# A change to a kernel

A Trainium2 kernel in Tile. Each change is traced through the code before it is run; then its result is given, and at the end why.

## The inputs

From the reference program:

~~~python
D_MODEL = 1024
BATCH = 1
SEQ = 1024
DEPTH = 2
GRID_W = 64
CTX_LEN = 256
EPS = 1e-6
ROPE_THETA = 10000.0
N_MOD = 6
GROUP_W = D_MODEL // 4
CONV_W = GROUP_W
CONV_KSIZE = 31
GLA_HEADS = GROUP_W // 64
GLA_DV = 64
GLA_DK = 32
GLA_RANK = 16
GLA_TAU = 16.0
ATT_HEADS = GROUP_W // 64
ATT_KV_HEADS = ATT_HEADS // 2
ATT_DH = 64
RET_HEADS = GROUP_W // 64
RET_DV = 64
RET_DK = 32
CHUNK = 64
Q_BLOCK = 128
D_FF = 4 * D_MODEL
IN_SPLITS = (CONV_W, CONV_W,
             GLA_HEADS * GLA_DK, GLA_HEADS * GLA_DK, GLA_HEADS * GLA_DV, GLA_HEADS * GLA_DV, GLA_RANK,
             ATT_HEADS * ATT_DH, ATT_KV_HEADS * ATT_DH, ATT_KV_HEADS * ATT_DH,
             RET_HEADS * RET_DK, RET_HEADS * RET_DK, RET_HEADS * RET_DV, RET_HEADS * RET_DV)
P_IN = sum(IN_SPLITS)
MIX_W = CONV_W + GLA_HEADS * GLA_DV + ATT_HEADS * ATT_DH + RET_HEADS * RET_DV
kernel_name = 'hybrid_parallel_groups_prefix_ctx_dit'
_first_inputs = setup_inputs
_narrow_inputs = setup_inputs
~~~

The reference program's inputs, by name, type and shape:

~~~text
x: float32 [1, 1024, 1024]
c: float32 [1, 1024]
ctx: float32 [1, 256, 1024]
c_ctx: float32 [1024]
w_mod: float32 [2, 1024, 6144]
b_mod: float32 [2, 6144]
norm1_g: float32 [2, 1024]
norm2_g: float32 [2, 1024]
w_in: float32 [2, 1024, 2576]
conv_w_dw: float32 [2, 31, 256]
conv_b_dw: float32 [2, 256]
conv_ln_g: float32 [2, 256]
conv_ln_b: float32 [2, 256]
conv_w_pw: float32 [2, 256, 256]
conv_b_pw: float32 [2, 256]
gla_w_a_f: float32 [2, 16, 128]
gla_b_a_f: float32 [2, 128]
gla_w_a_b: float32 [2, 16, 128]
gla_b_a_b: float32 [2, 128]
gla_norm_g: float32 [2, 4, 64]
att_q_norm_g: float32 [2, 64]
att_k_norm_g: float32 [2, 64]
ret_norm_g: float32 [2, 4, 64]
w_out: float32 [2, 1024, 1024]
w_up: float32 [2, 1024, 4096]
w_down: float32 [2, 4096, 1024]
final_norm_g: float32 [1024]
~~~

## The kernel

This version passes the check below. Parts that the changes do not touch are left out, as marked.

~~~python
from contextlib import ExitStack
import numpy as np
import concourse.bass as bass
import concourse.tile as tile
from concourse import mybir
F32 = mybir.dt.float32
F32R = mybir.dt.float32r
I32 = mybir.dt.int32
AF = mybir.ActivationFunctionType
ALU = mybir.AluOpType
AX = mybir.AxisListType
D = 1024
KD = 8
NCTX = 256
NLAT = 1024
NT = NCTX + NLAT
NTILE = NT // 128
CT = NCTX // 128
FF = 4096
P_IN = 2576
EPS = 1e-6
FC = 256
SLAB = 1056
TOK = [(0, 256), (256, 512), (768, 512)]
C_CONV, C_GLA, C_GLAZ, C_GATE_R, C_ATT, C_RET, C_GATE_G = 0, 512, 1280, 1024, 1296, 1808, 2320
def _consts():
    p = np.arange(128)
    parts = {}
# ... lines 29 to 40 left out
    hp = lg[p // 32][:, None]
# ... lines 42 to 48 left out
    for nm, hd in (("ret", 32), ("att", 64)):
# ... lines 50 to 58 left out
    return np.ascontiguousarray(np.concatenate(list(parts.values()), axis=1).astype(np.float32)), off
CST, OFF = _consts()
VROWS = {}
# ... lines 62 to 64 left out
    VROWS[_n] = (_o, _c)
# ... lines 66 to 71 left out
    def get(self, name, side="left", bufs=1, **kw):
        cm = self.tc.tile_pool(name=name, bufs=bufs, side=side, **kw)
        self.open[name] = cm
        return cm.__enter__()
    def close(self, *names):
        for n in names:
            self.open.pop(n).__exit__(None, None, None)
def build(tc, a, cst, out, dbg=None):
    nc = tc.nc
    pools = Pools(tc)
    PS = bass.MemoryType.PSUM
    dbg = dbg or {}
    cpool = pools.get("cpool")
# ... lines 85 to 87 left out
    def bank():
        return psp.tile([128, 512], F32, tag="bank", name="bank")
# ... lines 90 to 94 left out
    ones = cpool.tile([128, 128], F32, name="ones")
    nc.gpsimd.memset(ones, 1.0)
    eps = cpool.tile([128, 1], F32, name="eps")
    nc.gpsimd.memset(eps, EPS)
    xdram = dram.tile([128, KD, NT], F32, name="xdram")
# ... lines 100 to 112 stand in the diff
            mm(ps, lh, rh, i == 0, False)
            mm(ps, lh, rl, False, False)
            mm(ps, ll, rh, False, i == n - 1)
    W = {}
# ... lines 117 to 121 left out
    def load_slab(src, k, n):
        st = W["p"].tile([128, SLAB], F32, tag="wst", name="wst", bufs=W["st"])
        if isinstance(src, list):
            o = 0
            v = st[:, :k * n].rearrange("p (k n) -> p k n", k=k)
            for s, w in src:
                nc.sync.dma_start(out=v[:, :, o:o + w], in_=s)
                o += w
        else:
            nc.sync.dma_start(out=st[:, :k * n].rearrange("p (k n) -> p k n", k=k), in_=src)
        hi = W["p"].tile([128, SLAB], F32R, tag="whi", name="whi")
        lo = W["p"].tile([128, SLAB], F32R, tag="wlo", name="wlo")
        split(hi[:, :k * n], lo[:, :k * n], st[:, :k * n])
        return (hi[:, :k * n].rearrange("p (k n) -> p k n", k=k), lo[:, :k * n].rearrange("p (k n) -> p k n", k=k))
    vecs = []
# ... lines 137 to 143 stand in the diff
    with tc.tile_pool(name="init", bufs=2) as ip:
        r = ip.tile([16, 128], F32, tag="rc", name="rc")
        nc.sync.dma_start(out=r[0:8, :], in_=a["c"].rearrange("o (k p) -> (o k) p", p=128))
# ... lines 147 to 153 stand in the diff
                src = a[n] if n == "final_norm_g" else a[n][l]
                if n in ("gla_norm_g", "ret_norm_g"):
                    src = src.rearrange("(c h) d -> c (h d)", c=2)
                else:
                    src = src.rearrange("(c p) -> c p", p=128)
# ... lines 159 to 170 left out
            nc.sync.dma_start(out=wa[l][16:17, 128:256], in_=a["gla_b_a_b"][l:l + 1, :])
    def vec(l, name, i=0):
        o, _ = VROWS[name]
# ... lines 174 to 192 stand in the diff
                                    vec(l, ("norm1_g", "norm2_g")[which], k), op0=ALU.add, op1=ALU.mult)
    def act_tiles():
        r = []
        for t, (o, n) in enumerate(TOK):
            hi = actp.tile([128, KD, n], F32R, tag=f"ahi{t}", name=f"ahi{t}")
            lo = actp.tile([128, KD, n], F32R, tag=f"alo{t}", name=f"alo{t}")
            r.append((hi, lo))
        return r
    def rstd_bcast(pool, xt, n):
        acc = pool.tile([128, 512], F32, tag="nacc", name="nacc", bufs=1)
        nc.scalar.activation(acc[:, :n], xt[:, 0, :], AF.Square)
# ... lines 204 to 214 stand in the diff
        seg = 1 if t == 0 else 0
        r = rstd_bcast(pool, xt, n)
        hi, lo = dst
        for k in range(KD):
            s = pool.tile([128, 512], F32, tag="nsq", name="nsq", bufs=2)
            nc.vector.scalar_tensor_tensor(s[:, :n], xt[:, k, :], msc1[l][:, which, k, seg:seg + 1], r[:, :n],
                                           op0=ALU.mult, op1=ALU.mult)
            sh = mod(l, 3 * which, k, seg)
            nc.scalar.activation(hi[:, k, :], s[:, :n], AF.Identity, bias=sh)
            nc.vector.scalar_tensor_tensor(lo[:, k, :], s[:, :n], sh, hi[:, k, :].bitcast(F32),
                                           op0=ALU.add, op1=ALU.subtract)
    def new_x():
# ... lines 227 to 264 stand in the diff
        convp = pools.get("convp")
        u = convp.tile([128, 2, 1325], F32, name="u")
        for half in range(2):
# ... lines 268 to 294 stand in the diff
            uo = 15 if t == 0 else o + 30
# ... lines 296 to 321 stand in the diff
            yv = yacc[:, half, c_lo:c_lo + wtot]
            for tap in range(31):
                uv = u[:, half, c_lo + tap:c_lo + tap + wtot]
                wv = wdw[l][:, 2 * tap + half:2 * tap + half + 1]
                if tap == 0:
# ... lines 327 to 343 stand in the diff
                nc.sync.dma_start(out=attraw[i, :, 256:512], in_=st[:, 256:512])
            else:
# ... lines 346 to 352 stand in the diff
            t = 0 if i < 2 else (1 if i < 6 else 2)
            return y[t], i * 128 - TOK[t][0]
        mp = pools.get("mp", side="right", bufs=2)
        mc = {}
        for nm in ("maskf", "maskb", "tri", "ind", "retm", "blk", "retqf", "retqb", "retkd", "retdec", "cosret", "sinret"):
# ... lines 358 to 362 left out
        abuf = {}
        for nm in ("f", "b"):
# ... lines 365 to 368 left out
        gkv = mp.tile([128, NTILE, 2, 64], F32, name="gkv", bufs=1)
        gdec = mp.tile([128, NTILE, 2, 2], F32, name="gdec", bufs=1)
        gsf = mp.tile([128, 64], F32, name="gsf", bufs=1)
        gsb = mp.tile([128, 64], F32, name="gsb", bufs=1)
        rq = mp.tile([128, NTILE, 128], F32, name="rq", bufs=1)
        rkv = mp.tile([128, NTILE, 64], F32, name="rkv", bufs=1)
# ... lines 375 to 411 stand in the diff
                    mm3(b[:, 0:256], [(whi[:, k, ds], wlo[:, k, ds], shi[:, k, :], slo[:, k, :]) for k in range(2)])
                    hi, lo = y[t]
                    bp = vec(l, "conv_b_pw", d)
# ... lines 415 to 420 stand in the diff
            if first:
                src = part
# ... lines 423 to 440 stand in the diff
            (hi, lo), c0 = ytile(i)
# ... lines 442 to 447 stand in the diff
            q, k, v, z = rawt[:, 0:128], rawt[:, 128:256], rawt[:, 256:512], rawt[:, 512:528]
            b = bank()
            tr(b[0:16, 0:128], z)
# ... lines 451 to 490 stand in the diff
                    tr(b[:, 256 + d_ * 128:256 + (d_ + 1) * 128], en[:, d_, :])
# ... lines 492 to 523 stand in the diff
                bo = bank()
                qe = mp.tile([128, 4, 128], F32, tag="gqeb", name="gqe2")
                nc.gpsimd.tensor_tensor(qe, gq[:, i, :][:, None, :].to_broadcast([128, 4, 128]), blkb, op=ALU.mult)
            for c in (1, 0):
                cs = slice(64 * c, 64 * c + 64)
                zero = first and c == 1
                if need_o and not zero:
                    for h_ in range(4):
                        mm(bo[cs, h_ * 64:(h_ + 1) * 64], qe[:, h_, cs], gsb, True, True)
                if zero:
                    if need_o:
                        nc.vector.memset(bo[cs, 0:256], 0.0)
                    nc.vector.tensor_copy(gsb, gkv[:, i, c, :])
# ... lines 537 to 553 stand in the diff
                sb = mc["sinret"][:, j * 16:(j + 1) * 16][:, None, None, :].to_broadcast([128, 8, 2, 16])
                nc.vector.tensor_tensor(t1, xv, cb, op=ALU.mult)
                nc.gpsimd.tensor_tensor(t2, xv, sb, op=ALU.mult)
                rv = rp.rearrange("p (h t d) -> p h t d", t=2, d=16)
                nc.vector.tensor_tensor(rv[:, :, 0, :], t1[:, :, 0, :], t2[:, :, 1, :], op=ALU.subtract)
# ... lines 559 to 574 stand in the diff
                tr(b[:, 128:256], k)
                kt = mp.tile([128, 128], F32, tag="rkt", name="rkt")
                nc.scalar.copy(kt, b[:, 128:256])
                nc.scalar.copy(rq[:, i, :], b[:, 0:128])
# ... lines 579 to 599 stand in the diff
                bo = bank()
                if not first:
                    qe = mp.tile([128, 4, 128], F32, tag="rqe", name="rqe2")
                    nc.gpsimd.tensor_tensor(qe, rq[:, i, :][:, None, :].to_broadcast([128, 4, 128]),
                                            mc["retqb"].rearrange("p (h c) -> p h c", h=4), op=ALU.mult)
                    for h_ in range(4):
                        mm(bo[:, h_ * 64:(h_ + 1) * 64], qe[:, h_, :], rsb, True, True)
            if first:
                nc.vector.tensor_copy(rsb, rkv[:, i, :])
# ... lines 609 to 629 stand in the diff
        nc.sync.dma_start(out=sina.rearrange("p a b -> p (a b)"), in_=cslice("sinatt"))
        gain = ap_.tile([128, 6, 64], F32, name="gain", bufs=1)
        for h_ in range(6):
            src = a["att_q_norm_g" if h_ < 4 else "att_k_norm_g"][l:l + 1, :]
# ... lines 634 to 643 left out
        def att_prep(i):
# ... lines 645 to 648 left out
            nc.sync.dma_start(out=rw[:, h0 * 64:384], in_=attraw[i, :, h0 * 64:384])
            nc.sync.dma_start(out=ve[:, i, :, 64:128], in_=attraw[i, :, 384:512].rearrange("p (h d) -> p h d", h=2))
            xv = rw.rearrange("p (h d) -> p h d", d=64)[:, h0:6, :]
            sq = ap_.tile([128, 6, 64], F32, tag="asq", name="asq")
# ... lines 653 to 660 stand in the diff
                j = i - CT
                t1 = ap_.tile([128, 6, 2, 32], F32, tag="at1", name="at1")
                t2 = ap_.tile([128, 6, 2, 32], F32, tag="at2", name="at2")
# ... lines 664 to 710 left out
        def att_main(t, h_):
# ... lines 712 to 720 left out
            vo = 64 if h_ % 2 == 0 else 0
            for j in kts:
                js = slice(j * 128, (j + 1) * 128)
                bs = bank()
# ... lines 725 to 750 stand in the diff
                o, n = TOK[t]
                nc.sync.dma_start(out=dbg["y"][0][:, :, o:o + n], in_=y[t][0].bitcast(F32))
                nc.sync.dma_start(out=dbg["y"][1][:, :, o:o + n], in_=y[t][1].bitcast(F32))
        open_w()
        xp, xt = new_x()
# ... lines 756 to 759 left out
        np_ = pools.get("nrm")
# ... lines 761 to 776 left out
        hp = pools.get("hp", bufs=2)
# ... lines 778 to 799 left out
        def down(c, t):
            n = TOK[t][1]
            seg = 1 if t == 0 else 0
            if t == tts[0]:
                wd[c] = [load_slab(w_dn[:, c * NF + f:c * NF + f + 1, :], 1, 1024) for f in range(NF)]
            hh, hl = hid.pop((c, t))
            for d in range(8):
                ds = slice(d * 128, (d + 1) * 128)
# ... lines 808 to 818 stand in the diff
                o, n = TOK[t]
# ... lines 820 to 825 stand in the diff
                if t > 0:
                    nc.sync.dma_start(out=xdram[:, :, TOK[t][0]:TOK[t][0] + TOK[t][1]], in_=xt[t])
            pools.close("nrm", "xp")
# ... lines 829 to 869 left out
~~~

## The check

Each version is built for the chip and then run in the instruction-level simulator with its race detector on. The run must end, and the outputs must be finite and agree with the reference within bounds. A version can fail by a data race, a semaphore race, a deadlock, NaN or inf, wrong values, a read of memory that it has not written, or a refusal by the build. The simulator fills memory that was never written with NaN and refuses most reads of bytes that still belong to an earlier tile. Tile gives a tile its slot at its first write; tiles of one tag take their slots in the order in which the code first writes them, while other ready work may be reordered; a deadlock over slots is found when the kernel is built.

## Change 1, to the kernel above

~~~diff
--- before.py
+++ after.py
@@ -100,13 +100,28 @@
     attraw = dram.tile([NTILE, 128, 512], F32, name="attraw")
     retraw = dram.tile([NTILE, 128, 512], F32, name="retraw")
     gatedr = dram.tile([128, 4, NT], F32, name="gatedr")
+    sets = {"silu": "silu_and_others", "exp": "natural_log_exp_and_others"}
+    cur = {"set": None, "users": [], "load": None}
+    def act(out_, in_, func, want=None, **kw):
+        if want is not None and want != cur["set"]:
+            ld = nc.scalar.preload_act_table_set(sets[want]).ins
+            for u_ in cur["users"]:
+                after_(ld, u_)
+            cur.update(set=want, users=[], load=ld)
+        i_ = nc.scalar.activation(out_, in_, func, **kw).ins
+        if want is not None:
+            after_(i_, cur["load"])
+            cur["users"].append(i_)
+    def after_(after, before):
+        tc.add_manual_dep(after, before.name, mybir.DependencyInfo(mybir.DependencyClass.NoSync, mybir.DependencyReason.DATA),
+                          reason="table")
     def split(hi, lo, src):
         nc.scalar.copy(hi, src)
         nc.vector.tensor_tensor(lo, src, hi.bitcast(F32), op=ALU.subtract)
     def tr(ps, src, n=128):
         nc.tensor.transpose(ps, src, ident[:n, :n])
-    def mm(ps, lhsT, rhs, start, stop, free=False):
-        nc.tensor.matmul(ps, lhsT=lhsT, rhs=rhs, start=start, stop=stop, skip_group_check=free)
+    def mm(ps, lhsT, rhs, start, stop):
+        nc.tensor.matmul(ps, lhsT=lhsT, rhs=rhs, start=start, stop=stop)
     def mm3(ps, pairs):
         n = len(pairs)
         for i, (lh, ll, rh, rl) in enumerate(pairs):
@@ -137,7 +152,8 @@
     for l in range(2):
         vecs.append(cpool.tile([128, NV], F32, name=f"vec{l}"))
     wdw = [cpool.tile([128, 62], F32, name=f"wdw{l}") for l in range(2)]
-    scT = cpool.tile([128, KD, 2], F32, name="scT")
+    scT = cpool.tile([128, KD, 32], F32, name="scT")
+    nc.vector.memset(scT, 0.0)
     wa = [cpool.tile([17, 256], F32, name=f"wa{l}") for l in range(2)]
     mods = [cpool.tile([128, 48, 2], F32, name=f"mods{l}") for l in range(2)]
     msc1 = [cpool.tile([128, 2, KD, 2], F32, name=f"msc{l}") for l in range(2)]
@@ -147,7 +163,7 @@
         nc.sync.dma_start(out=r[8:16, :], in_=a["c_ctx"].rearrange("(k p) -> k p", p=128))
         b = bank()
         tr(b[:, 0:16], r, 16)
-        nc.scalar.activation(scT.rearrange("p k c -> p c k"), b[:, 0:16].rearrange("p (c k) -> p c k", c=2), AF.Silu)
+        act(scT[:, :, 0:2].rearrange("p k c -> p c k"), b[:, 0:16].rearrange("p (c k) -> p c k", c=2), AF.Silu, "silu")
         for l in range(2):
             r = ip.tile([NV, 128], F32, tag="rv", name="rv")
             for n, (o, c) in VROWS.items():
@@ -174,19 +190,46 @@
         return vecs[l][:, o + i:o + i + 1]
     def mod(l, which, k, seg):
         return mods[l][:, which * 8 + k, seg:seg + 1]
-    def emit_mods(l, pool, js, width=2):
-        wm = a["w_mod"][l].rearrange("(k p) n -> p k n", p=128)
-        for j0 in js:
-            st = pool.tile([128, KD, 128 * width], F32, tag="wm", name="wm", bufs=3)
-            nc.sync.dma_start(out=st, in_=wm[:, :, j0 * 128:(j0 + width) * 128])
-            b = bank()
-            for j in range(width):
+    def emit_mods(l, pool, parts):
+        o, _ = VROWS["b_mod"]
+        for p in parts:
+            for hf in range(2):
+                acc = bank()
                 for k in range(KD):
-                    mm(b[:, 2 * j:2 * j + 2], st[:, k, j * 128:(j + 1) * 128], scT[:, k, :], k == 0, k == KD - 1)
-            o, _ = VROWS["b_mod"]
-            nc.vector.tensor_tensor(
-                mods[l][:, j0:j0 + width, :], b[:, 0:2 * width].rearrange("p (j c) -> p j c", c=2),
-                vecs[l][:, o + j0:o + j0 + width].unsqueeze(2).to_broadcast([128, width, 2]), op=ALU.add)
+                    st = pool.tile([128, 4, 256], F32, tag="wm", name="wm", bufs=2)
+                    src = a["w_mod"][l][k * 128:(k + 1) * 128, p * 2048:(p + 1) * 2048].rearrange("r (q n) -> r q n", q=4)
+                    nc.gpsimd.dma_start(out=st, in_=src[:, :, hf * 256:(hf + 1) * 256])
+                    for q in range(4):
+                        mm(acc[32 * q:32 * q + 32, 0:256], scT[:, k, :], st[:, q, :], k == 0, k == KD - 1)
+                    yield
+                ev = pool.tile([128, 256], F32, tag="wme", name="wme", bufs=1)
+                nc.vector.tensor_copy(ev, acc[:, 0:256])
+                b = bank()
+                for j in range(2):
+                    tr(b[:, j * 128:(j + 1) * 128], ev[:, j * 128:(j + 1) * 128])
+                mv = mods[l][:, p * 16:(p + 1) * 16, :].rearrange("p (q f j) c -> p q f j c", q=4, f=2)[:, :, hf]
+                bv = vecs[l][:, o + p * 16:o + (p + 1) * 16].rearrange("p (q f j) -> p q f j", q=4, f=2)[:, :, hf]
+                nc.vector.tensor_tensor(mv, b[:, 0:256].rearrange("p (j q x) -> p q j x", j=2, q=4)[:, :, :, 0:2],
+                                        bv.unsqueeze(3).to_broadcast([128, 4, 2, 2]), op=ALU.add)
+                yield
+    def run(*streams):
+        streams = [(iter(g), w, []) for g, w in streams]
+        busy = True
+        while busy:
+            busy = False
+            for gens, w, live in streams:
+                while len(live) < w:
+                    g = next(gens, None)
+                    if g is None:
+                        break
+                    live.append(g)
+                for g in list(live):
+                    busy = True
+                    if next(g, run) is run:
+                        live.remove(g)
+    def step(g, n_=1):
+        for _ in range(n_):
+            next(g, None)
     def emit_msc(l, which):
         for k in range(KD):
             nc.vector.tensor_scalar(msc1[l][:, which, k, :], mods[l][:, (1 + 3 * which) * 8 + k, :], 1.0,
@@ -204,11 +247,11 @@
         for k in range(1, KD):
             s = pool.tile([128, 512], F32, tag="nsq", name="nsq", bufs=2)
             nc.scalar.activation(s[:, :n], xt[:, k, :], AF.Square)
-            nc.vector.tensor_tensor(acc[:, :n], acc[:, :n], s[:, :n], op=ALU.add)
+            nc.gpsimd.tensor_tensor(acc[:, :n], acc[:, :n], s[:, :n], op=ALU.add)
         b = bank()
         mm(b[:, :n], ones, acc[:, :n], True, True)
-        nc.scalar.activation(acc[:, :n], b[:, :n], AF.Ln, bias=eps, scale=1.0 / D)
-        nc.scalar.activation(acc[:, :n], acc[:, :n], AF.Exp, scale=-0.5)
+        act(acc[:, :n], b[:, :n], AF.Ln, "exp", bias=eps, scale=1.0 / D)
+        act(acc[:, :n], acc[:, :n], AF.Exp, "exp", scale=-0.5)
         return acc
     def norm_mod(l, which, pool, xt, t, dst):
         n = TOK[t][1]
@@ -227,38 +270,68 @@
         xp = pools.get("xp")
         return xp, [xp.tile([128, KD, n], F32, name=f"x{t}") for t, (o, n) in enumerate(TOK)]
     open_w()
+    sg = pools.get("sg", side="right", bufs=2)
     xp, xt = new_x()
     np_ = pools.get("nrm")
-    with tc.tile_pool(name="xin", bufs=2, side="right") as xin:
-        emit_mods(0, xin, range(0, 16), width=1)
-        emit_msc(0, 0)
-        for i in range(NTILE):
-            src = a["ctx"][0, i * 128:(i + 1) * 128, :] if i < CT else a["x"][0, (i - CT) * 128:(i - CT + 1) * 128, :]
-            xi = xin.tile([128, D], F32, tag="xi", name="xi")
-            nc.sync.dma_start(out=xi, in_=src)
-            t = 0 if i < 2 else (1 if i < 6 else 2)
-            c0 = i * 128 - TOK[t][0]
-            for g in range(2):
-                b = bank()
-                for j in range(4):
-                    tr(b[:, j * 128:(j + 1) * 128], xi[:, (4 * g + j) * 128:(4 * g + j + 1) * 128])
-                dst = xt[t][:, 4 * g:4 * g + 4, c0:c0 + 128]
-                srcb = b.rearrange("p (j c) -> p j c", j=4)
-                if g:
-                    nc.scalar.copy(dst, srcb)
-                else:
-                    nc.vector.tensor_copy(dst, srcb)
-        h = act_tiles()
-        for t in range(3):
-            norm_mod(0, 0, np_, xt[t], t, h[t])
-            nc.sync.dma_start(out=xdram[:, :, TOK[t][0]:TOK[t][0] + TOK[t][1]], in_=xt[t])
-        emit_mods(0, xin, range(16, 48), width=1)
-        emit_msc(0, 1)
-    pools.close("nrm", "xp")
+    xin = pools.get("xin", side="right", bufs=2)
+    mg = emit_mods(0, sg, [0])
+    for i in range(NTILE):
+        src = a["ctx"][0, i * 128:(i + 1) * 128, :] if i < CT else a["x"][0, (i - CT) * 128:(i - CT + 1) * 128, :]
+        step(mg, 2)
+        t = 0 if i < 2 else (1 if i < 6 else 2)
+        c0 = i * 128 - TOK[t][0]
+        for g in range(2):
+            xi = xin.tile([128, 512], F32, tag="xi", name="xi", bufs=2)
+            nc.sync.dma_start(out=xi, in_=src[:, g * 512:(g + 1) * 512])
+            b = bank()
+            for j in range(4):
+                tr(b[:, j * 128:(j + 1) * 128], xi[:, j * 128:(j + 1) * 128])
+            dst = xt[t][:, 4 * g:4 * g + 4, c0:c0 + 128]
+            srcb = b.rearrange("p (j c) -> p j c", j=4)
+            if g:
+                nc.scalar.copy(dst, srcb)
+            else:
+                nc.vector.tensor_copy(dst, srcb)
+    step(mg, 20)
+    emit_msc(0, 0)
+    h = act_tiles()
+    for t in range(3):
+        norm_mod(0, 0, np_, xt[t], t, h[t])
+        nc.sync.dma_start(out=xdram[:, :, TOK[t][0]:TOK[t][0] + TOK[t][1]], in_=xt[t])
+    pools.close("xin", "nrm", "xp")
     for l in range(2):
         last = l == 1
         tts = [1, 2] if last else [0, 1, 2]
         w_in = a["w_in"][l].rearrange("(k p) n -> p k n", p=128)
+        def granule(pieces, width):
+            sl = []
+            for q in range(4):
+                srcs = [(w_in[:, 2 * q:2 * q + 2, c0:c0 + w], w) for c0, w in pieces]
+                sl.append(load_slab(srcs, 2, width))
+            return sl
+        def colA(sl, c0, t):
+            b = bank()
+            n = TOK[t][1]
+            hi, lo = h[t]
+            mm3(b[:, :n], [(sl[k // 2][0][:, k % 2, c0:c0 + 128], sl[k // 2][1][:, k % 2, c0:c0 + 128], hi[:, k, :], lo[:, k, :])
+                           for k in range(KD)])
+            return b
+        def tokB(sl, c0, w, i):
+            b = bank()
+            t = 0 if i < 2 else (1 if i < 6 else 2)
+            r0 = i * 128 - TOK[t][0]
+            hi, lo = h[t]
+            mm3(b[:, :w], [(hi[:, k, r0:r0 + 128], lo[:, k, r0:r0 + 128], sl[k // 2][0][:, k % 2, c0:c0 + w],
+                            sl[k // 2][1][:, k % 2, c0:c0 + w]) for k in range(KD)])
+            return b
+        sl = granule([(C_GATE_R, 256), (C_GATE_G, 256)], 512)
+        for t in tts:
+            o, n = TOK[t]
+            for j in range(4):
+                b = colA(sl, j * 128, t)
+                st = sg.tile([128, 512], F32, tag="gst", name="gst")
+                act(st[:, :n], b[:, :n], AF.Silu, "silu")
+                nc.sync.dma_start(out=gatedr[:, j, o:o + n], in_=st[:, :n])
         rawp = pools.get("rawp")
         yacc = rawp.tile([128, 2, 1295], F32, name="yacc")
         glaraw = rawp.tile([128, NTILE, 528], F32, name="glaraw")
@@ -268,27 +341,6 @@
             nc.gpsimd.memset(u[:, half, 0:15], 0.0)
             nc.gpsimd.memset(u[:, half, 271:286], 0.0)
             nc.gpsimd.memset(u[:, half, 1310:1325], 0.0)
-        def granule(pieces, width):
-            sl = []
-            for q in range(4):
-                srcs = [(w_in[:, 2 * q:2 * q + 2, c0:c0 + w], w) for c0, w in pieces]
-                sl.append(load_slab(srcs, 2, width))
-            return sl
-        def colA(sl, c0, t):
-            b = bank()
-            n = TOK[t][1]
-            hi, lo = h[t]
-            mm3(b[:, :n], [(sl[k // 2][0][:, k % 2, c0:c0 + 128], sl[k // 2][1][:, k % 2, c0:c0 + 128], hi[:, k, :], lo[:, k, :])
-                           for k in range(KD)])
-            return b
-        def tokB(sl, c0, w, i):
-            b = bank()
-            t = 0 if i < 2 else (1 if i < 6 else 2)
-            r0 = i * 128 - TOK[t][0]
-            hi, lo = h[t]
-            mm3(b[:, :w], [(hi[:, k, r0:r0 + 128], lo[:, k, r0:r0 + 128], sl[k // 2][0][:, k % 2, c0:c0 + w],
-                            sl[k // 2][1][:, k % 2, c0:c0 + w]) for k in range(KD)])
-            return b
         sl = granule([(C_CONV, 512)], 512)
         for t in tts:
             o, n = TOK[t]
@@ -296,26 +348,17 @@
             for half in range(2):
                 bg = colA(sl, 256 + half * 128, t)
                 th = convp.tile([128, 512], F32, tag="th", name="th", bufs=2)
-                nc.scalar.activation(th[:, :n], bg[:, :n], AF.Tanh, scale=0.5)
+                act(th[:, :n], bg[:, :n], AF.Tanh, "silu", scale=0.5)
                 ba = colA(sl, half * 128, t)
                 nc.vector.scalar_tensor_tensor(u[:, half, uo:uo + n], th[:, :n], 1.0, ba[:, :n], op0=ALU.add, op1=ALU.mult)
+        mg = emit_mods(0, sg, [1, 2] if l == 0 else [])
         sl = granule([(C_GLA, 512), (C_GLAZ, 16)], 528)
         for i in range(NTILE):
+            step(mg, 2)
             b = tokB(sl, 0, 264, i)
             nc.scalar.copy(glaraw[:, i, 0:264], b[:, 0:264])
             b = tokB(sl, 264, 264, i)
             nc.vector.tensor_copy(glaraw[:, i, 264:528], b[:, 0:264])
-        sl = granule([(C_RET, 512)], 512)
-        for i in range(NTILE):
-            st = convp.tile([128, 512], F32, tag="rst", name="rst", bufs=2)
-            if last and i < CT:
-                b = tokB(sl, 128, 384, i)
-                nc.vector.tensor_copy(st[:, 128:512], b[:, 0:384])
-                nc.sync.dma_start(out=retraw[i, :, 128:512], in_=st[:, 128:512])
-            else:
-                b = tokB(sl, 0, 512, i)
-                nc.vector.tensor_copy(st, b)
-                nc.sync.dma_start(out=retraw[i], in_=st)
         c_lo = 271 if last else 0
         wtot = 1024 if last else 1295
         for half in range(2):
@@ -327,17 +370,43 @@
                     nc.vector.tensor_scalar(yv, uv, wv, vec(l, "conv_b_dw", half), op0=ALU.mult, op1=ALU.add)
                 else:
                     nc.vector.scalar_tensor_tensor(yv, uv, wv, yv, op0=ALU.mult, op1=ALU.add)
-        sl = granule([(C_GATE_R, 256), (C_GATE_G, 256)], 512)
+        sl = granule([(C_RET, 512)], 512)
+        for i in range(NTILE):
+            step(mg, 2)
+            st = sg.tile([128, 512], F32, tag="rst", name="rst")
+            if last and i < CT:
+                b = tokB(sl, 128, 384, i)
+                nc.vector.tensor_copy(st[:, 128:512], b[:, 0:384])
+                nc.sync.dma_start(out=retraw[i, :, 128:512], in_=st[:, 128:512])
+            else:
+                b = tokB(sl, 0, 512, i)
+                nc.vector.tensor_copy(st, b)
+                nc.sync.dma_start(out=retraw[i], in_=st)
+        def ycv(t, hf):
+            yo = 0 if t == 0 else TOK[t][0] + 15
+            return yacc[:, hf, yo:yo + TOK[t][1]]
         for t in tts:
             o, n = TOK[t]
-            for j in range(4):
-                b = colA(sl, j * 128, t)
-                st = convp.tile([128, 512], F32, tag="gst", name="gst", bufs=2)
-                nc.scalar.activation(st[:, :n], b[:, :n], AF.Silu)
-                nc.sync.dma_start(out=gatedr[:, j, o:o + n], in_=st[:, :n])
+            b = bank()
+            for hf in range(2):
+                mm(b[:, :n], ones, ycv(t, hf), hf == 0, hf == 1)
+            b2 = bank()
+            for hf in range(2):
+                nc.vector.scalar_tensor_tensor(ycv(t, hf), b[:, :n], -1.0 / 256, ycv(t, hf), op0=ALU.mult, op1=ALU.add)
+                sq = convp.tile([128, 512], F32, tag="th", name="csq", bufs=2)
+                nc.scalar.activation(sq[:, :n], ycv(t, hf), AF.Square)
+                mm(b2[:, :n], ones, sq[:, :n], hf == 0, hf == 1)
+            r = convp.tile([128, 512], F32, tag="th", name="crs", bufs=2)
+            act(r[:, :n], b2[:, :n], AF.Ln, "exp", bias=eps, scale=1.0 / 256)
+            act(r[:, :n], r[:, :n], AF.Exp, "exp", scale=-0.5)
+            for hf in range(2):
+                nc.vector.tensor_tensor(ycv(t, hf), ycv(t, hf), r[:, :n], op=ALU.mult)
+        for t in tts:
+            for hf in range(2):
+                act(ycv(t, hf), ycv(t, hf), AF.Silu, "silu", bias=vec(l, "conv_ln_b", hf), scale=vec(l, "conv_ln_g", hf))
         sl = granule([(C_ATT, 512)], 512)
         for i in range(NTILE):
-            st = convp.tile([128, 512], F32, tag="rst", name="rst", bufs=2)
+            st = sg.tile([128, 512], F32, tag="rst", name="rst")
             if last and i < CT:
                 b = tokB(sl, 256, 256, i)
                 nc.scalar.copy(st[:, 256:512], b[:, 0:256])
@@ -346,7 +415,9 @@
                 b = tokB(sl, 0, 512, i)
                 nc.scalar.copy(st, b)
                 nc.sync.dma_start(out=attraw[i], in_=st)
-        pools.close("convp")
+        if l == 0:
+            emit_msc(0, 1)
+        pools.close("convp", "sg")
         close_w()
         y = act_tiles()
         def ytile(i):
@@ -375,37 +446,17 @@
         rsf = mp.tile([128, 64], F32, name="rsf", bufs=1)
         rsb = mp.tile([128, 64], F32, name="rsb", bufs=1)
         def conv_tail():
-            pieces = [(t, c) for t in tts for c in range(0, TOK[t][1], 256)]
-            def yv(t, c, hf):
-                yo = c + (0 if t == 0 else TOK[t][0] + 15)
-                return yacc[:, hf, yo:yo + 256]
-            for t, c in pieces:
-                b = bank()
-                for hf in range(2):
-                    mm(b[:, 0:256], ones, yv(t, c, hf), hf == 0, hf == 1)
-                b2 = bank()
-                for hf in range(2):
-                    nc.vector.scalar_tensor_tensor(yv(t, c, hf), b[:, 0:256], -1.0 / 256, yv(t, c, hf), op0=ALU.mult, op1=ALU.add)
-                    sq = mp.tile([128, 256], F32, tag="csq", name="csq", bufs=2)
-                    nc.scalar.activation(sq, yv(t, c, hf), AF.Square)
-                    mm(b2[:, 0:256], ones, sq, hf == 0, hf == 1)
-                r = mp.tile([128, 256], F32, tag="crs", name="crs", bufs=1)
-                nc.scalar.activation(r, b2[:, 0:256], AF.Ln, bias=eps, scale=1.0 / 256)
-                nc.scalar.activation(r, r, AF.Exp, scale=-0.5)
-                for hf in range(2):
-                    nc.vector.tensor_tensor(yv(t, c, hf), yv(t, c, hf), r, op=ALU.mult)
-            st = mp.tile([128, 2, 256], F32, tag="wpw", name="wpw", bufs=1)
+            st = mp.tile([128, 2, 256], F32, name="wpw", bufs=1)
             nc.sync.dma_start(out=st, in_=a["conv_w_pw"][l].rearrange("(k p) n -> p k n", p=128))
             whi = mp.tile([128, 2, 256], F32R, tag="wpwh", name="wpwh", bufs=1)
             wlo = mp.tile([128, 2, 256], F32R, tag="wpwl", name="wpwl", bufs=1)
             split(whi, wlo, st)
-            for t, c in pieces:
-                shi = mp.tile([128, 2, 256], F32R, tag="gqef", name="shi")
-                slo = mp.tile([128, 2, 256], F32R, tag="gqeb", name="slo")
+            for t, c in [(t, c) for t in tts for c in range(0, TOK[t][1], 256)]:
+                shi = mp.tile([128, 2, 256], F32R, tag="shi", name="shi", bufs=1)
+                slo = mp.tile([128, 2, 256], F32R, tag="slo", name="slo", bufs=1)
                 for hf in range(2):
-                    v_ = yv(t, c, hf)
-                    nc.scalar.activation(v_, v_, AF.Silu, bias=vec(l, "conv_ln_b", hf), scale=vec(l, "conv_ln_g", hf))
-                    split(shi[:, hf, :], slo[:, hf, :], v_)
+                    split(shi[:, hf, :], slo[:, hf, :], ycv(t, hf)[:, c:c + 256])
+                yield
                 for d in range(2):
                     b = bank()
                     ds = slice(d * 128, (d + 1) * 128)
@@ -415,6 +466,7 @@
                     nc.scalar.activation(hi[:, d, c:c + 256], b[:, 0:256], AF.Identity, bias=bp)
                     nc.vector.scalar_tensor_tensor(lo[:, d, c:c + 256], b[:, 0:256], bp, hi[:, d, c:c + 256].bitcast(F32),
                                                    op0=ALU.add, op1=ALU.subtract)
+                yield
         def finish(o_ps, part, first, i, norm_name, gate0, yblk):
             os_ = mp.tile([128, 4, 64], F32, tag="gla", name="fo")
             of = os_.rearrange("p h d -> p (h d)")
@@ -423,18 +475,23 @@
             else:
                 nc.vector.tensor_tensor(of, o_ps, part, op=ALU.add)
                 src = of
+            yield
             sq = mp.tile([128, 4, 64], F32, tag="gen", name="fsq")
             nc.scalar.activation(sq.rearrange("p h d -> p (h d)"), src, AF.Square)
             ss = mp.tile([128, 4], F32, tag="fss", name="fss")
             nc.vector.tensor_reduce(ss, sq, axis=AX.X, op=ALU.add)
-            nc.scalar.activation(ss, ss, AF.Ln, bias=eps, scale=1.0 / 64)
-            nc.scalar.activation(ss, ss, AF.Exp, scale=-0.5)
+            yield
+            act(ss, ss, AF.Ln, "exp", bias=eps, scale=1.0 / 64)
+            act(ss, ss, AF.Exp, "exp", scale=-0.5)
+            yield
             nc.vector.tensor_tensor(os_, src.rearrange("p (h d) -> p h d", h=4), ss.unsqueeze(2).to_broadcast([128, 4, 64]), op=ALU.mult)
+            yield
             b = bank()
             for hf in range(2):
                 tr(b[:, hf * 128:(hf + 1) * 128], of[:, hf * 128:(hf + 1) * 128])
             gt = mp.tile([128, 2, 128], F32, tag="gke", name="fg")
             nc.sync.dma_start(out=gt, in_=gatedr[:, gate0:gate0 + 2, i * 128:(i + 1) * 128])
+            yield
             for hf in range(2):
                 nc.vector.scalar_tensor_tensor(gt[:, hf, :], b[:, hf * 128:(hf + 1) * 128], vec(l, norm_name, hf), gt[:, hf, :],
                                                op0=ALU.mult, op1=ALU.mult)
@@ -442,6 +499,7 @@
             split(hi[:, yblk:yblk + 2, c0:c0 + 128], lo[:, yblk:yblk + 2, c0:c0 + 128], gt)
         def hs(h_):
             return slice(32 * h_, 32 * h_ + 32)
+        gdone = set()
         def gla1(i):
             need_o = not (last and i < CT)
             rawt = glaraw[:, i, :]
@@ -451,40 +509,48 @@
             zt = mp.tile([17, 128], F32, tag="zt", name="zt")
             nc.gpsimd.memset(zt, 1.0)
             nc.scalar.copy(zt[0:16, :], b[0:16, 0:128])
+            yield
             b = bank()
             mm(b[:, 0:256], zt, wa[l], True, True)
+            yield
             ab = mp.tile([128, 256], F32, tag="gab", name="gab")
             nc.scalar.activation(ab, b[:, 0:256], AF.Abs)
-            nc.scalar.activation(ab, ab, AF.Exp, scale=-1.0)
-            nc.scalar.activation(ab, ab, AF.Ln, bias=1.0)
+            act(ab, ab, AF.Exp, "exp", scale=-1.0)
+            act(ab, ab, AF.Ln, "exp", bias=1.0)
             la = mp.tile([128, 256], F32, tag="gla", name="gla")
             nc.vector.scalar_tensor_tensor(la, b[:, 0:256], 0.0, ab, op0=ALU.min, op1=ALU.subtract)
-            b = bank()
-            for j in range(4):
-                mm(b[:, j * 128:(j + 1) * 128], mc["tri"][:, j * 128:(j + 1) * 128], la[:, (j // 2) * 128:(j // 2) * 128 + 128], True, True)
+            yield
             bd = bank()
             for d_ in range(2):
                 mm(bd[:, 2 * d_:2 * d_ + 2], la[:, d_ * 128:(d_ + 1) * 128], mc["ind"], True, True)
-            nc.scalar.activation(gdec[:, i, :, :].rearrange("p a b -> p (a b)"), bd[:, 0:4], AF.Exp)
+            act(gdec[:, i, :, :].rearrange("p a b -> p (a b)"), bd[:, 0:4], AF.Exp, "exp")
+            b = bank()
+            for j in range(4):
+                mm(b[:, j * 128:(j + 1) * 128], mc["tri"][:, j * 128:(j + 1) * 128], la[:, (j // 2) * 128:(j // 2) * 128 + 128], True, True)
+            yield
             ex = mp.tile([128, 4, 128], F32, tag="gex", name="gex")
-            nc.scalar.activation(ex.rearrange("p a b -> p (a b)"), b, AF.Exp)
+            act(ex.rearrange("p a b -> p (a b)"), b, AF.Exp, "exp")
             en = mp.tile([128, 2, 128], F32, tag="gen", name="gen")
             b4 = b.rearrange("p (a b) -> p a b", a=4)
             if need_o:
-                nc.scalar.activation(en, b4[:, 0:4:2, :], AF.Exp, scale=-1.0)
+                act(en, b4[:, 0:4:2, :], AF.Exp, "exp", scale=-1.0)
             ke = mp.tile([128, 2, 128], F32, tag="gke", name="gke")
             nc.vector.tensor_tensor(ke, ex[:, 1:4:2, :], k[:, None, :].to_broadcast([128, 2, 128]), op=ALU.mult)
-            bk = [bank(), bank()]
+            yield
+            gkf = mp.tile([128, 2, 64], F32, tag="gkf", name="gkf")
             for c in range(2):
                 cs = slice(64 * c, 64 * c + 64)
+                bk = bank()
                 for d_ in range(2):
                     for h_ in range(4):
-                        mm(bk[c][hs(h_), d_ * 64:d_ * 64 + 64], ke[cs, d_, hs(h_)], v[cs, h_ * 64:(h_ + 1) * 64], True, True)
-                nc.scalar.copy(gkv[:, i, c, :], bk[c][:, 64:128])
+                        mm(bk[hs(h_), d_ * 64:d_ * 64 + 64], ke[cs, d_, hs(h_)], v[cs, h_ * 64:(h_ + 1) * 64], True, True)
+                nc.scalar.copy(gkf[:, c, :], bk[:, 0:64])
+                nc.scalar.copy(gkv[:, i, c, :], bk[:, 64:128])
             if need_o:
                 qd = mp.tile([128, 2, 128], F32, tag="gqd", name="gqd")
                 nc.vector.tensor_tensor(qd, ex[:, 0:4:2, :], q[:, None, :].to_broadcast([128, 2, 128]), op=ALU.mult)
                 nc.vector.tensor_tensor(en, en, k[:, None, :].to_broadcast([128, 2, 128]), op=ALU.mult)
+                yield
                 b = bank()
                 for d_ in range(2):
                     tr(b[:, d_ * 128:(d_ + 1) * 128], qd[:, d_, :])
@@ -492,32 +558,39 @@
                 kt = mp.tile([128, 2, 128], F32, tag="gkt", name="gkt")
                 nc.scalar.copy(kt, b[:, 256:512].rearrange("p (a b) -> p a b", a=2))
                 nc.scalar.copy(gq[:, i, :], b[:, 128:256])
+                qes = []
                 for d_, nm in ((0, "f"), (1, "b")):
                     qe = mp.tile([128, 4, 128], F32, tag="gqe" + nm, name="gqe" + nm)
                     nc.vector.tensor_tensor(qe, b[:, d_ * 128:(d_ + 1) * 128][:, None, :].to_broadcast([128, 4, 128]), blkb, op=ALU.mult)
-                    if d_ == 0:
-                        qef = qe
+                    qes.append(qe)
+                qef = qes[0]
+                for d_, nm in ((0, "f"), (1, "b")):
+                    yield
                     bs = bank()
-                    mm(bs, kt[:, d_, :], qe.rearrange("p h c -> p (h c)"), True, True)
+                    mm(bs, kt[:, d_, :], qes[d_].rearrange("p h c -> p (h c)"), True, True)
                     nc.vector.copy_predicated(abuf[nm, i % 2].rearrange("p (h c) -> p h c", h=4), (maskf, maskb)[d_],
                                               bs.rearrange("p (h c) -> p h c", h=4))
+                yield
                 bo = bank()
             for c in range(2):
                 cs = slice(64 * c, 64 * c + 64)
                 if need_o:
+                    zero = i == 0 and c == 0
                     for h_ in range(4):
                         os_ = slice(h_ * 64, (h_ + 1) * 64)
-                        if c == 0:
-                            mm(bo[:, os_], abuf["f", i % 2][:, h_ * 128:(h_ + 1) * 128], v[:, os_], h_ == 0, False, True)
-                            mm(bo[:, os_], abuf["b", i % 2][:, h_ * 128:(h_ + 1) * 128], v[:, os_], False, False, True)
-                        if i > 0 or c > 0:
-                            mm(bo[cs, os_], qef[:, h_, cs], gsf, False, h_ == 3, True)
+                        ac = slice(h_ * 128 + 64 * c, h_ * 128 + 64 * c + 64)
+                        mm(bo[cs, os_], abuf["f", i % 2][:, ac], v[:, os_], True, False)
+                        mm(bo[cs, os_], abuf["b", i % 2][:, ac], v[:, os_], False, zero)
+                        if not zero:
+                            mm(bo[cs, os_], qef[:, h_, cs], gsf, False, True)
                 if i == 0 and c == 0:
-                    nc.vector.tensor_copy(gsf, bk[c][:, 0:64])
+                    nc.vector.tensor_copy(gsf, gkf[:, c, :])
                 else:
-                    nc.vector.scalar_tensor_tensor(gsf, gsf, gdec[:, i, 0, c:c + 1], bk[c][:, 0:64], op0=ALU.mult, op1=ALU.add)
+                    nc.vector.scalar_tensor_tensor(gsf, gsf, gdec[:, i, 0, c:c + 1], gkf[:, c, :], op0=ALU.mult, op1=ALU.add)
             if need_o:
                 nc.scalar.copy(rawt[:, 0:256], bo[:, 0:256])
+            gdone.add(i)
+            yield
         def gla2(i, first):
             need_o = not (last and i < CT)
             if need_o:
@@ -537,17 +610,18 @@
                 else:
                     nc.vector.scalar_tensor_tensor(gsb, gsb, gdec[:, i, 1, c:c + 1], gkv[:, i, c, :], op0=ALU.mult, op1=ALU.add)
             if need_o:
-                finish(bo[:, 0:256], glaraw[:, i, 0:256], False, i, "gla_norm_g", 0, 2)
+                yield from finish(bo[:, 0:256], glaraw[:, i, 0:256], False, i, "gla_norm_g", 0, 2)
         def ret1(i):
             need_o = not (last and i < CT)
             rawt = mp.tile([128, 512], F32, tag="rraw", name="rraw", bufs=2)
             c0 = 0 if need_o else 128
             nc.sync.dma_start(out=rawt[:, c0:], in_=retraw[i, :, c0:])
             v = rawt[:, 256:512]
+            yield
             if i >= CT:
                 rp = mp.tile([128, 256], F32, tag="rrp", name="rrp")
-                t1 = mp.tile([128, 8, 2, 16], F32, tag="rt1", name="rt1")
-                t2 = mp.tile([128, 8, 2, 16], F32, tag="rt2", name="rt2")
+                t1 = mp.tile([128, 8, 2, 16], F32, tag="rt1", name="rt1", bufs=1)
+                t2 = mp.tile([128, 8, 2, 16], F32, tag="rt2", name="rt2", bufs=1)
                 xv = rawt[:, 0:256].rearrange("p (h t d) -> p h t d", t=2, d=16)
                 j = i - CT
                 cb = mc["cosret"][:, j * 16:(j + 1) * 16][:, None, None, :].to_broadcast([128, 8, 2, 16])
@@ -559,16 +633,21 @@
                 nc.vector.tensor_tensor(rv[:, :, 1, :], t1[:, :, 1, :], t2[:, :, 0, :], op=ALU.add)
             else:
                 rp = rawt
+            yield
             q, k = rp[:, 0:128], rp[:, 128:256]
             kd = mp.tile([128, 2, 4, 32], F32, tag="rkd", name="rkd")
             for d_ in range(2):
                 nc.vector.tensor_tensor(kd[:, d_], k.rearrange("p (h d) -> p h d", h=4),
                                         mc["retkd"][:, 4 * d_:4 * d_ + 4].unsqueeze(2).to_broadcast([128, 4, 32]), op=ALU.mult)
+            yield
             bk = bank()
             for d_ in range(2):
                 for h_ in range(4):
                     mm(bk[hs(h_), d_ * 64:(d_ + 1) * 64], kd[:, d_, h_, :], v[:, h_ * 64:(h_ + 1) * 64], True, True)
+            rkf = mp.tile([128, 64], F32, tag="rkf", name="rkf")
+            nc.scalar.copy(rkf, bk[:, 0:64])
             nc.scalar.copy(rkv[:, i, :], bk[:, 64:128])
+            yield
             if need_o:
                 b = bank()
                 tr(b[:, 0:128], q)
@@ -579,21 +658,25 @@
                 qe = mp.tile([128, 4, 128], F32, tag="rqe", name="rqe")
                 nc.vector.tensor_tensor(qe, b[:, 0:128][:, None, :].to_broadcast([128, 4, 128]),
                                         mc["retqf"].rearrange("p (h c) -> p h c", h=4), op=ALU.mult)
+                yield
                 bs = bank()
                 mm(bs, kt, qe.rearrange("p h c -> p (h c)"), True, True)
                 am = mp.tile([128, 512], F32, tag="ram", name="ram", bufs=1)
                 nc.vector.tensor_tensor(am, bs, mc["retm"], op=ALU.mult)
+                yield
                 bo = bank()
                 for h_ in range(4):
                     os_ = slice(h_ * 64, (h_ + 1) * 64)
                     mm(bo[:, os_], am[:, h_ * 128:(h_ + 1) * 128], v[:, os_], True, i == 0)
                     if i > 0:
                         mm(bo[:, os_], qe[:, h_, :], rsf, False, True)
+                while i not in gdone:
+                    yield
                 nc.scalar.copy(glaraw[:, i, 256:512], bo[:, 0:256])
             if i == 0:
-                nc.vector.tensor_copy(rsf, bk[:, 0:64])
+                nc.vector.tensor_copy(rsf, rkf)
             else:
-                nc.vector.scalar_tensor_tensor(rsf, rsf, mc["retdec"], bk[:, 0:64], op0=ALU.mult, op1=ALU.add)
+                nc.vector.scalar_tensor_tensor(rsf, rsf, mc["retdec"], rkf, op0=ALU.mult, op1=ALU.add)
         def ret2(i, first):
             need_o = not (last and i < CT)
             if need_o:
@@ -609,21 +692,12 @@
             else:
                 nc.vector.scalar_tensor_tensor(rsb, rsb, mc["retdec"], rkv[:, i, :], op0=ALU.mult, op1=ALU.add)
             if need_o:
-                finish(bo[:, 0:256], glaraw[:, i, 256:512], first, i, "ret_norm_g", 2, 6)
-        conv_tail()
-        for i in range(NTILE):
-            gla1(i)
-            ret1(i)
-        order = list(range(CT - 1, -1, -1)) + list(range(NTILE - 1, CT - 1, -1))
-        for n_, i in enumerate(order):
-            gla2(i, n_ == 0)
-            ret2(i, n_ == 0)
+                yield from finish(bo[:, 0:256], glaraw[:, i, 256:512], first, i, "ret_norm_g", 2, 6)
+        run(([conv_tail()], 1), ((gla1(i) for i in range(NTILE)), 2), ((ret1(i) for i in range(NTILE)), 2))
+        back = [(i, n_ == 0) for n_, i in enumerate(list(range(CT - 1, -1, -1)) + list(range(NTILE - 1, CT - 1, -1)))]
+        run(((g for i, f in back for g in (gla2(i, f), ret2(i, f))), 2))
         pools.close("mp", "rawp")
         ap_ = pools.get("ap", bufs=2)
-        if not last:
-            emit_mods(1, ap_, range(0, 48, 1), width=1)
-            emit_msc(1, 0)
-            emit_msc(1, 1)
         cosa = ap_.tile([128, 8, 32], F32, name="cosa", bufs=1)
         sina = ap_.tile([128, 8, 32], F32, name="sina", bufs=1)
         nc.sync.dma_start(out=cosa.rearrange("p a b -> p (a b)"), in_=cslice("cosatt"))
@@ -653,8 +727,15 @@
             nc.scalar.activation(sq[:, h0:6, :], xv, AF.Square)
             ss = ap_.tile([128, 6], F32, tag="ass", name="ass")
             nc.vector.tensor_reduce(ss[:, h0:6], sq[:, h0:6, :], axis=AX.X, op=ALU.add)
-            nc.scalar.activation(ss[:, h0:6], ss[:, h0:6], AF.Ln, bias=eps, scale=1.0 / 64)
-            nc.scalar.activation(ss[:, h0:6], ss[:, h0:6], AF.Exp, scale=-0.5)
+            rs = ap_.tile([128, 6], F32, tag="ars", name="ars")
+            r2 = ap_.tile([128, 6], F32, tag="ar2", name="ar2")
+            act(rs[:, h0:6], ss[:, h0:6], AF.Ln, "exp", bias=eps, scale=1.0 / 64)
+            act(rs[:, h0:6], rs[:, h0:6], AF.Exp, "exp", scale=-0.5)
+            nc.vector.tensor_scalar(ss[:, h0:6], ss[:, h0:6], 1.0 / 64, EPS, op0=ALU.mult, op1=ALU.add)
+            nc.vector.tensor_tensor(r2[:, h0:6], rs[:, h0:6], rs[:, h0:6], op=ALU.mult)
+            nc.vector.tensor_tensor(r2[:, h0:6], r2[:, h0:6], ss[:, h0:6], op=ALU.mult)
+            nc.vector.tensor_scalar(r2[:, h0:6], r2[:, h0:6], -0.5, 1.5, op0=ALU.mult, op1=ALU.add)
+            nc.vector.tensor_tensor(ss[:, h0:6], rs[:, h0:6], r2[:, h0:6], op=ALU.mult)
             nc.vector.tensor_tensor(xv, xv, ss[:, h0:6].unsqueeze(2).to_broadcast([128, nh, 64]), op=ALU.mult)
             nc.vector.tensor_tensor(xv, xv, gain[:, h0:6, :], op=ALU.mult)
             if i >= CT:
@@ -725,26 +806,30 @@
                 mm(bs[:, :n], ka[:, kv, js], qa[:, h_, o:o + n], True, False)
                 mm(bs[:, :n], kb[:, kv, js], qb[:, :n], False, True)
                 p = ap_.tile([128, 512], F32, tag="aP", name="aP", bufs=4)
-                nc.scalar.activation(p[:, :n], bs[:, :n], AF.Exp, scale=0.125)
+                act(p[:, :n], bs[:, :n], AF.Exp, "exp", scale=0.125)
                 mm(bo[:, :n], ve[:, j, kv, vo:vo + 128], p[:, :n], j == 0, j == kts[-1])
             r0 = 0 if h_ % 2 == 0 else 64
             s0 = 64 - r0
             rc = ap_.tile([128, 512], F32, tag="arc", name="arc", bufs=2)
-            nc.scalar.activation(rc[r0:r0 + 64, :n], bo[s0:s0 + 64, :n], AF.Ln)
-            nc.scalar.activation(rc[r0:r0 + 64, :n], rc[r0:r0 + 64, :n], AF.Exp, scale=-1.0)
+            act(rc[r0:r0 + 64, :n], bo[s0:s0 + 64, :n], AF.Ln, "exp")
+            act(rc[r0:r0 + 64, :n], rc[r0:r0 + 64, :n], AF.Exp, "exp", scale=-1.0)
             nc.vector.tensor_tensor(rc[r0:r0 + 64, :n], bo[r0:r0 + 64, :n], rc[r0:r0 + 64, :n], op=ALU.mult)
             hi, lo = y[t]
             blk = 4 + h_ // 2
             split(hi[r0:r0 + 64, blk, :], lo[r0:r0 + 64, blk, :], rc[r0:r0 + 64, :n])
         for i in range(NTILE):
             att_prep(i)
-        for t in tts:
+        def maxes(t, h_):
             o, n = TOK[t]
-            for h_ in range(4):
-                for j in range(n // 128):
-                    att_max(o // 128 + j, h_)
-            for h_ in range(4):
-                att_main(t, h_)
+            for j in range(n // 128):
+                att_max(o // 128 + j, h_)
+        seq = [(t, h_) for t in tts for h_ in range(4)]
+        for n_ in range(2):
+            maxes(*seq[n_])
+        for n_, u_ in enumerate(seq):
+            att_main(*u_)
+            if n_ + 2 < len(seq):
+                maxes(*seq[n_ + 2])
         pools.close("ap")
         if "y" in dbg and dbg.get("l", 0) == l:
             for t in tts:
@@ -808,11 +893,16 @@
                 b = bank()
                 mm3(b[:, :n], [(wd[c][f][0][:, 0, ds], wd[c][f][1][:, 0, ds], hh[:, f, :n], hl[:, f, :n]) for f in range(NF)])
                 nc.vector.scalar_tensor_tensor(xt[t][:, d, :], b[:, :n], mod(l, 5, d, seg), xt[t][:, d, :], op0=ALU.mult, op1=ALU.add)
+        mg = emit_mods(1, hp, [0, 1, 2] if not last else [])
         up(*units[0])
         for i, u_ in enumerate(units):
+            step(mg, 2)
             if i + 1 < len(units):
                 up(*units[i + 1])
             down(*u_)
+        if not last:
+            emit_msc(1, 0)
+            emit_msc(1, 1)
         pools.close("hp")
         if "x" in dbg and dbg.get("l", 0) == l:
             for t in tts:
@@ -820,6 +910,7 @@
                 nc.sync.dma_start(out=dbg["x"][:, :, o:o + n], in_=xt[t])
         np_ = pools.get("nrm")
         if not last:
+            sg = pools.get("sg", side="right", bufs=2)
             h = act_tiles()
             for t in range(3):
                 norm_mod(1, 0, np_, xt[t], t, h[t])
~~~

### Trace

1. Hunks in order.
 - `act`/`after_`: adds table preloads and NoSync edges; `mm` loses `free`.
 - `scT` grows to [128, 8, 32], zeroed; `emit_mods` becomes a generator using `wm`, `wme`, and banks `acc`, `b`; `run` and `step` are new.
 - `rstd_bcast`: adds move to GpSimd on SBUF tiles.
 - Entry: `sg` and `xin` pools on the right; `xi` halves.
 - Gate columns move first; `rst`/`gst` move to `sg`; depthwise conv and its norm come before `rawp` consumers.
 - `conv_tail`, `finish`, `gla1`, `gla2`, `ret1`, `ret2` become generators; new tiles `gkf`, `rkf`; `shi`, `slo` get tags of their own; new set `gdone`.
 - Driver: three interleaved streams, then a backward stream of width 2.
 - Attention: Newton step on `ss`; `att_max` moved ahead by two units.
 - FFN: layer 1 mods stepped through the units; `sg` reopened.

2. `act`: does any edge point backward? On a set change `ld` is placed after the collected `users`, and each later call runs `after_(i_, cur["load"])`. Every edge goes from earlier trace order to later, so these edges alone form no cycle. The Trainium skill lists tanh, exp and ln set members, but does not list what `silu_and_others` holds; that stays open and bears on table choice only.

3. `emit_mods`: four accumulations are open in one bank, `acc[32 * q:32 * q + 32, 0:256]`, each with `k == 0` as start. The Trainium skill's PSUM page says a first matmul clears a bank over the 32-partition quadrants it writes, and that groups in different quadrants are independent. Stationary width is 32, so each q writes exactly one quadrant. Partition starts 0, 32, 64, 96 are the column-tile positions. No group erases another.

4. Index check of mods: column p·2048 + q·512 + hf·256 + j·128 gives block p·16 + 4q + 2hf + j, which is `(q f j)` with q=4, f=2, j=2. After transposing, columns of `b` are j·128 + 32q + x, read as `(j q x)` with x 0:2. `scT[:, :, 0:2]` holds the two conditions and the memset fills the other 30. The values match.

5. Are the mods finished before use? One half yields 8 + 1 = 9 times, so a part takes 18 resumes. Entry loop: 10 × 2 = 20 plus `step(mg, 20)`, enough for part 0 (blocks 0–15), which `emit_msc(0, 0)` reads. Parts 1 and 2 take 36; the GLA and RET loops give 20 + 20 = 40 before `emit_msc(0, 1)`. Layer 1 needs 54; the unit list is left out, so that count is not closed here. `acc` stays live across other banks, yet its release (the copy to `ev`) waits on no later bank.

6. Conv norm: t=0 reads columns 0:256; t=1 begins at 256 + 15 = 271; t=2 ends at 768 + 15 + 512 = 1295, the tile's width. The `th` slots go csq0, csq1, then crs, and csq0 is free once its matmul into `b2` has run. Closed by `mm(b2[:, :n], ones, sq[:, :n], hf == 0, hf == 1)`.

7. The driver. `run(([conv_tail()], 1), (gla1..., 2), (ret1..., 2))` fills both widths in round 1, so gla1(0), gla1(1), ret1(0), ret1(1) all start together and advance one section per round, in that order.

8. Sections of gla1 with `need_o` (layer 0: `last` false, so always true): zt; wa matmul; `ab`/`la`; `bd`/`b`; `ex`/`ke`; `bk`/`qd`; `qes`; bs f; bs b; `bo` with gsf and `gdone.add(i)`. The yields number 9 before the last of these, so `gdone` gains 0 and 1 in round 10. The `gsf` write of gla1(0) and the read by gla1(1) both lie in round 10, with gla1(0) entire before gla1(1): that state is in order.

9. Sections of ret1: (1) DMA; (2) rotation or `rp = rawt`; (3) `kd`; (4) `bk`, `rkf`, `rkv`; (5) `b`, `kt`, `qe`; (6) `bs`, `am`; (7) `bo` matmuls, then `while i not in gdone: yield`. So section 7 is reached in round 7, three rounds before `gdone` has anything.

10. Is `rsf` written before it is read? Round 7, ret1(0): i = 0, so it issues only the `am` matmuls, then meets the `while` and yields. Its `nc.vector.tensor_copy(rsf, rkf)` stands after the loop. Same round, ret1(1): i = 1, and `mm(bo[:, os_], qe[:, h_, :], rsf, False, True)` is traced under `if i > 0`. No statement has written `rsf` yet: it is allocated by `rsf = mp.tile([128, 64], F32, name="rsf", bufs=1)`, the next printed lines are `rsb` and `conv_tail`, and its only writers are the two lines at the end of ret1. The copy is traced in round 10.

11. Could dependence tracking repair it? Dependencies follow traced order, so a later write is ordered after the read, not before. `rsf` moreover receives its slot at its first write, and here a read precedes that. In layer 0 the read is of memory never written. Were it allowed through, NaN would enter `bo` and then `glaraw`; later pairs (2,3), (4,5) would also use a state one tile old whenever the first of the pair waits in the `while`.

12. `am` with `bufs=1`: am of ret1(1) waits for ret1(0)'s `bo` matmuls, which need only am0, `v` and a bank; nothing there waits on am1. `rt1`/`rt2` live within one section. No cycle among these.

13. Backward stream: gla2 and ret2 update `gsb`/`rsb` before their first yield, so state order holds. `gkf`, `rkf` are written from PSUM by ScalarE before use. In attention, `r2` and `rs` are each written before being read on the same columns `h0:6`.

14. Weighing: the early read of `rsf` follows from fixed Python order and occurs on every schedule, in layer 0's first pair of ret1. Nothing earlier in the printed code was found illegal. The expected first failure is a read of a tile that has never been written; stale-state wrong values would only come behind it.

Verdict before the run: it reads memory that it has not written, or goes out of bounds (chance of passing: 3 in 100).

### Result

The version read memory that it had not written, or went out of bounds.

~~~text
RuntimeError: Attempt to read data for sbuf tensor rsf_2909 (id: 295) accessed memory that's potentially conflicting with
  - rst_2822 (line 409, 
~~~

## Trying a fix

Step 10 found this fault: the read named in the message is ret1(1)'s of `rsf`, traced before ret1(0)'s `tensor_copy(rsf, rkf)`. The bytes under rsf_2909 last belonged to rst_2822, a tile of the closed `sg` pool; 409 is that tile's line, and the message is cut there. The repair must put the wait before any use of the state.

~~~diff
--- before.py
+++ after.py
@@ -660,9 +660,11 @@
                                         mc["retqf"].rearrange("p (h c) -> p h c", h=4), op=ALU.mult)
                 yield
+                while i not in gdone:
+                    yield
                 bs = bank()
                 mm(bs, kt, qe.rearrange("p h c -> p (h c)"), True, True)
+                yield
                 am = mp.tile([128, 512], F32, tag="ram", name="ram", bufs=1)
                 nc.vector.tensor_tensor(am, bs, mc["retm"], op=ALU.mult)
-                yield
                 bo = bank()
                 for h_ in range(4):
@@ -671,6 +673,4 @@
                     if i > 0:
                         mm(bo[:, os_], qe[:, h_, :], rsf, False, True)
-                while i not in gdone:
-                    yield
                 nc.scalar.copy(glaraw[:, i, 256:512], bo[:, 0:256])
             if i == 0:
~~~

Both members of a pair leave the wait in round 10 and take their last section in round 11, the lower tile first, so `rsf` is written before the next tile reads it. The overwrite of `glaraw` still follows gla1(i). With `am` beside its readers, its single slot is never requested in between. Two `bs` banks stay held over one yield, a small slot risk. Later faults that the first hid, in attention, FFN or pool space, weigh most. Chance of passing: 77 in 100.

The patched version passed the check.

The run confirms that the read and the missing order are gone; the patched version was not run on a chip. The message names the two tiles but no reader: "ret1(1)'s" comes from the trace. "must put the wait before any use of the state" is too strong, since by the code updating `rsf` before the `while` would also mend it. The patch cures the fault, but traces the `bs` and `bo` work after gla1(i), giving up that interleaving.

## Why change 1 failed

Dependencies follow traced order, as step 11 says, so no edge puts a later write of `rsf` before an earlier read. A wait between a tile's use of the state and its update therefore lets the next generator read first. Before the change, `gla1(i)` and `ret1(i)` ran to completion in turn.

By the code, a chip would be harmed too (not run): tile 1 would use foreign bytes, and tile 3 a state without tile 2.

The trace in hindsight. The verdict before the run was right. Steps 8 to 10 decided it, and their counts hold. Step 11 is false in "the read is of memory never written": the message shows that the bytes still belonged to `rst`, so its "NaN would enter" does not follow; foreign bytes would. Its slot rule and its one-tile-old state hold on recount. That stale state in later pairs is gone from the patched version, since each tile's output and update now share one section after the wait. Step 2's table contents and step 5's unit count rest on text not printed. The patched version ran with both unchanged: its right values show that the unit count sufficed, while the table contents are not settled for the chip.

To carry over. When sequential calls become interleaved generators, check for each carried tile that its update is traced before the next generator's read. A `yield` of any kind between a generator's own use of the tile and its update is safe only if the next generator cannot reach its read before that update is traced.
